# A change to a kernel

A Trainium2 kernel in raw Bass. Each change is traced through the code before it is run; then its result is given, and at the end why.

## The inputs

From the reference program:

~~~python
D_MODEL = 1024
BATCH = 1
SEQ = 512
DEPTH = 1
DEC_BATCH = 8
DEC_SEQ = 1
PAST_LEN = 2048
PAGE_SIZE = 128
N_META = 16
GLA_HEADS = 4
GLA_DK = 64
GLA_DV = 128
GLA_LOWRANK = 16
GLA_GATE_TAU = 16.0
GLA_CHUNK = 64
SWA_HEADS = 8
SWA_KV_HEADS = 2
SWA_HEAD_DIM = 64
SWA_GROUP = SWA_HEADS // SWA_KV_HEADS
WINDOW = 128
SWA_BLOCK = 128
NUM_BUCKETS = 32
MAX_DISTANCE = 128
N_EXPERTS = 32
TOP_K = 4
D_FF = 1024
SWIGLU_ALPHA = 1.702
SWIGLU_LIMIT = 7.0
MOE_BLOCK = 128
RMS_EPS = 1e-6
GLA_QK = GLA_HEADS * GLA_DK
GLA_V = GLA_HEADS * GLA_DV
SWA_Q = SWA_HEADS * SWA_HEAD_DIM
SWA_KV = SWA_KV_HEADS * SWA_HEAD_DIM
MIX_WIDTH = GLA_V + SWA_Q
IN_SIZES = (GLA_QK, GLA_QK, GLA_V, GLA_V, GLA_LOWRANK, SWA_Q, SWA_KV, SWA_KV)
D_IN = GLA_QK * 2 + GLA_V * 2 + GLA_LOWRANK + SWA_Q + SWA_KV * 2
kernel_name = "hymba_gla_swa_sink_moe_step"
_drawn_inputs = setup_inputs
def setup_inputs(seed: int = 0) -> dict:
    key = jax.random.key(seed)
    ks = iter(jax.random.split(key, 32))
    f32 = jnp.float32
    def nrm(shape, scale=1.0):
        return jax.random.normal(next(ks), shape, f32) * scale
    def gain(shape):
        return 1.0 + nrm(shape, 0.1)
    return {
        "x_prompt": nrm((BATCH, SEQ, D_MODEL)),
        "x_sample": nrm((DEC_BATCH, DEC_SEQ, D_MODEL)),
        "state_gla": nrm((DEPTH, DEC_BATCH, GLA_HEADS, GLA_DK, GLA_DV)),
        "cache_swa_k": nrm((DEPTH, DEC_BATCH, WINDOW, SWA_KV_HEADS, SWA_HEAD_DIM)),
        "cache_swa_v": nrm((DEPTH, DEC_BATCH, WINDOW, SWA_KV_HEADS, SWA_HEAD_DIM)),
        "meta_tokens": nrm((N_META, D_MODEL)),
        "rel_bias_table": nrm((NUM_BUCKETS, SWA_HEADS), 0.5),
        "g_mix": gain((DEPTH, D_MODEL)),
        "w_in": nrm((DEPTH, D_MODEL, D_IN), D_MODEL ** -0.5),
        "w_a_up": nrm((DEPTH, GLA_LOWRANK, GLA_QK), GLA_LOWRANK ** -0.5),
        "b_a": nrm((DEPTH, GLA_QK), 0.1),
        "g_gla_out": gain((DEPTH, GLA_DV)),
        "g_swa_out": gain((DEPTH, SWA_Q)),
        "attn_sinks": nrm((DEPTH, SWA_HEADS), 0.5),
        "w_out": nrm((DEPTH, MIX_WIDTH, D_MODEL), MIX_WIDTH ** -0.5),
        "g_ffn": gain((DEPTH, D_MODEL)),
        "w_router": nrm((DEPTH, D_MODEL, N_EXPERTS), D_MODEL ** -0.5),
        "b_router": nrm((DEPTH, N_EXPERTS), 0.01),
        "w_up": nrm((DEPTH, N_EXPERTS, D_MODEL, 2 * D_FF), D_MODEL ** -0.5),
        "b_up": nrm((DEPTH, N_EXPERTS, 2 * D_FF), 0.01),
        "w_down": nrm((DEPTH, N_EXPERTS, D_FF, D_MODEL), D_FF ** -0.5),
        "b_down": nrm((DEPTH, N_EXPERTS, D_MODEL), 0.01),
        "g_final": gain((D_MODEL,)),
    }
def setup_inputs(seed=0):
    import zlib
    import numpy as np
    out = dict(_drawn_inputs(seed))
    spreads = {}
    factors = {'attn_sinks': 8.0, 'b_up': 8.0, 'b_down': 8.0}
    for name, (base, spread) in spreads.items():
        noise = np.random.default_rng([zlib.crc32(name.encode()), seed]).standard_normal(out[name].shape)
        drawn = base * np.exp(spread * noise) if base else spread * noise
        out[name] = jnp.asarray(drawn.astype(out[name].dtype))
    for name, factor in factors.items():
        out[name] = (out[name] * factor).astype(out[name].dtype)
    return out
~~~

## The kernel

This version passes the check below. Parts that the changes do not touch are left out, as marked.

~~~python
import math
from contextlib import ExitStack
import concourse.bass as bass
from concourse import mybir
F32 = mybir.dt.float32
F32R = mybir.dt.float32r
BF16 = mybir.dt.bfloat16
I32 = mybir.dt.int32
U32 = mybir.dt.uint32
ALU = mybir.AluOpType
ACT = mybir.ActivationFunctionType
AX = mybir.AxisListType.X
P = 128
D = 1024
KT = D // P
SEQ, META, NS = 512, 16, 8
SMALL = META + NS
PT = SEQ // P
NTILE = PT + 1
T = SMALL + SEQ
HALF = T // 2
TOK = SEQ + NS
GH, DK, DV, LOWRANK, CHUNK = 4, 64, 128, 16, 64
QH, KVH, HD, WIN = 8, 2, 64, 128
NE, TOPK, FF = 32, 4, 1024
ALPHA, LIMIT, EPS, TAU = 1.702, 7.0, 1e-6, 16.0
BUCKETS = 32
GQ, GK, GV = 0, GH * DK, 2 * GH * DK
GR = GV + GH * DV
GA = GR + GH * DV
SQ = GA + LOWRANK
SK = SQ + QH * HD
SV = SK + KVH * HD
DIN = SV + KVH * HD
MASKED = -1e30
SUB = 64
MAXBLK = NE + TOK * TOPK // SUB
BLKS = MAXBLK + 2
EXTRA = (TOK - 1) // SUB
FAR = 65536.0
UNIT = 2048
UPU, DNU = 8, 4
UPB = UPU + DNU
HF = D // 2
SQRT_HD = HD ** -0.5
NVEC = 2 * KT + 2
SLOT = [9, 11, 10, 5, 6, 0, 1, 2, 3, 4, 7, 8]
def moe_layer(nc, x_prompt, x_sample, state_gla, cache_k, cache_v, meta, bias_tab, g_mix, w_in, w_a_up, b_a,
              g_gla, g_swa, sinks, w_out, g_ffn, w_router, b_router, w_up, b_up, w_down, b_down, g_final,
              bucket_hot, y_p, y_s, st_p, ck_p, cv_p, st_s, ck_s, cv_s):
    xn_dram = nc.dram_tensor("expert_inputs", (TOK, D), F32, kind="Internal").ap()
    slot_dram = nc.dram_tensor("slot_outputs", (TOK * TOPK, D), F32, kind="Internal").ap()
    xn_halves = xn_dram.rearrange("t (h x) -> (t h) x", h=2)
    slot_halves = slot_dram.rearrange("s (h x) -> (s h) x", h=2)
    skew_dram = nc.dram_tensor("bias_rows", (P, QH * 3 * P), F32, kind="Internal").ap()
    rows = [SMALL] + [P] * PT
    cols = [(0, SMALL)] + [(SMALL + P * i, SMALL + P * (i + 1)) for i in range(PT)]
    with ExitStack() as ctx:
        def sem(name):
            return ctx.enter_context(nc.semaphore(name))
        base = (nc.sbuf_base + 31) // 32 * 32
        room = (nc.sbuf_usable_end - base) // 32 * 32
        ctx.enter_context(nc.sbuf_tensor("arena", [P, (room - 64) // 4], F32))
        class Region:
            def __init__(self, start, end):
                self.at, self.end = start, end
            def __call__(self, name, shape, dt=F32):
                n = math.prod(shape[1:]) * (2 if dt == BF16 else 4)
                t = nc.alloc_sbuf_tensor_at(name, list(shape), dt, offset=base + self.at)
                self.at += (n + 31) // 32 * 32
                assert self.at <= self.end, (name, self.at, self.end)
                return t
# ... lines 73 to 75 left out
        END = room - 64
        keep = Region(KEEP0, END)
# ... lines 78 to 82 left out
        gates = keep("gates", [P, NTILE, TOPK])
        blk_expert = keep("blk_expert", [P, BLKS])
        blk_start = keep("blk_start", [P, BLKS])
        blk_row = keep("blk_row", [1, 2 * BLKS + 1], I32)
        expert_of_row = keep("expert_of_row", [P, 1])
        hit = keep("hit", [P, NTILE, 2, SUB], BF16)
        sel_up = keep("sel_up", [P, SUB], BF16)
        sel_dn = keep("sel_dn", [P, SUB], BF16)
        shifted = keep("shifted", [P, NTILE])
        slot_cols = keep("slot_cols", [P, NTILE, 8], BF16)
        found = keep("found", [P, 2])
        far_half = keep("far_half", [P, 1])
        row_idx = keep("row_idx", [P, 1], I32)
        out_idx = keep("out_idx", [P, 1], I32)
        out_idx_all = keep("out_idx_all", [P, BLKS], I32)
        R = Region(RAW0, SPL0)
        raw = R("raw", [P, UPB, UNIT])
        R = Region(SPL0, SPL0 + KT * T * 4)
        x_rows = R("x_rows", [P, HF])
        xT = R("xT", [P, UPU, SUB])
        aT = R("aT", [P, DNU, 2, SUB])
        aT_last = R("aT_last", [P, DNU, 2, SUB])
        act_g = R("act_g", [P, HF])
        act_s = R("act_s", [P, HF])
        act_l = R("act_l", [P, HF])
        y_rows = R("y_rows", [P, HF])
        R = Region(RAW0, SPL0)
        t_slots = [R(f"t_slots{i}", [P, TOPK, D]) for i in range(NTILE)]
        R = Region(SPL0 + KT * T * 4, WORK0 - 4 * D)
        g_final_bc = R("g_final_bc", [P, D])
        t_sq = R("t_sq", [P, D])
        t_diag = R("t_diag", [P, NTILE, 2, P])
        t_eps = R("t_eps", [P, 1])
        t_stat = R("t_stat", [P, NTILE, 4])
        R = Region(RAW0, SPL0)
        w_a_cols = R("w_a_cols", [P, KT, SV - GA])
        w_b_cols = R("w_b_cols", [P, KT, GV])
        w_c_cols = R("w_c_cols", [P, KT, GA - GV])
        w_d_cols = R("w_d_cols", [P, KT, DIN - SV])
# ... lines 122 to 124 left out
        R = Region(SPL0, KEEP0)
# ... lines 126 to 136 left out
        B = Region(gla0 + 3 * 2 * T * 4, R.at)
# ... lines 138 to 159 left out
        before = R("before", [P, P], BF16)
# ... lines 161 to 173 left out
        B = Region(SPL0, SPL0 + KT * T * 4)
# ... lines 175 to 177 left out
        B = Region(gla0, gla0 + 3 * 2 * T * 4)
        gla_state = B("gla_state", [P, 9, 2, DV])
        k_diag = Region(RAW0, RAW0 + UNIT * 4)("k_diag", [SMALL, NS, 2 * P])
        B = Region(RAW0, w_ab_end)
        w_out_sb = B("w_out_sb", [P, KT, D])
        xr = B("xr", [P, D])
        B = Region(w_c0, x_at)
# ... lines 185 to 194 left out
        B = Region(x_at + D * 4, SPL0)
# ... lines 196 to 208 left out
        B = Region(tables_at, SPL0 + KT * T * 4)
# ... lines 210 to 225 left out
        ps = ctx.enter_context(nc.psum_tensor("ps", [P, 8, 512], F32))
# ... lines 227 to 252 left out
        h2T_psum, h2T_ready, lg_psum, top_ready, gate_exp, routed = (
            sem("h2T_psum"), sem("h2T_ready"), sem("lg_psum"), sem("top_ready"), sem("gate_exp"), sem("routed"))
        pos_psum, over_made, over_psum, table_made = sem("pos_psum"), sem("over_made"), sem("over_psum"), sem("table_made")
        order_made, order_psum = sem("order_made"), sem("order_psum")
        mixer_left = sem("mixer_left")
        landed = [sem(f"landed{j}") for j in range(UPB)]
        rows_asked, weights_asked = sem("rows_asked"), sem("weights_asked")
        up_used, dn_used = sem("up_used"), sem("dn_used")
        hit_ready, list_psum, idx_ready, gathered = sem("hit_ready"), sem("list_psum"), sem("idx_ready"), sem("gathered")
        out_idx_ready, y_free = sem("out_idx_ready"), sem("y_free")
        xT_ready, x0_psum = sem("xT_ready"), sem("x0_psum")
        sel_up_ready, sel_dn_ready, up_bias_done, dn_bias_done = (
            sem("sel_up_ready"), sem("sel_dn_ready"), sem("up_bias_done"), sem("dn_bias_done"))
        g_ready, up_read, sigm_ready, a_ready = sem("g_ready"), sem("up_read"), sem("sigm_ready"), sem("a_ready")
        aT_ready = sem("aT_ready")
        y_ready, scattered = sem("y_ready"), sem("scattered")
        t_loaded, t_diags, t_pairs = [sem(f"t_loaded{t}") for t in range(NTILE)], sem("t_diags"), sem("t_pairs")
        t_rest_loaded, T_REST = ld_x, [48] + [32] * PT
        ld_gfinal, t_summed, t_root, t_y, t_stored = sem("ld_gfinal"), sem("t_summed"), sem("t_root"), sem("t_y"), sem("t_stored")
        dve_own, act_own, pool_own = sem("dve_own"), sem("act_own"), sem("pool_own")
        def bc(ap, axis, shape):
            return ap.unsqueeze(axis).to_broadcast(list(shape))
        def head(h):
            return slice(DK * (h % 2), DK * (h % 2) + DK), h // 2
        COLP = ([("ga", w_a_cols, 0), ("sk", w_a_cols, SK - GA), ("z0", None, 0), ("z1", None, P)]
                + [(f"sq{j}", w_a_cols, SQ - GA + j * P) for j in range(4)]
                + [("gk0", w_b_cols, GK), ("gk1", w_b_cols, GK + P), ("gq0", w_b_cols, GQ), ("gq1", w_b_cols, GQ + P)])
        NCOLP = 2 * len(COLP)
        NZ = 8
        NROWP = 2 + 3 * PT
        QUAD = [slice(32 * i, 32 * i + SMALL) for i in range(4)]
        LOADED_SAMPLE, LOADED_SMALL = 5 * 16, 7 * 16
        def state_bank(c):
            return 7 if c % 2 == 0 else (4 if c == 7 else 6)
        class Own:
            def __init__(self, eng, s, start=0):
                self.eng, self.s, self.start, self.n = eng, s, start, 0
            def step(self, ins):
                ins.then_inc(self.s, 1)
                self.n += 1
                return ins
            def settle(self):
                self.eng.wait_ge(self.s, self.start + self.n)
            def do(self, ins):
                self.step(ins)
                self.settle()
        NCONST = 20 + 4 * NTILE
        def pair_bank(t):
            return 2 * (t % 3)
        NB_ROW = blk_row[0:1, 2 * BLKS:2 * BLKS + 1]
        def block_count(e):
            return e.value_load(NB_ROW, min_val=NE, max_val=MAXBLK)
        def expert(e, b):
            if isinstance(b, int) and b == 0:
                return 0
            at = slice(b, b + 1) if isinstance(b, int) else bass.ds(b, 1)
            return e.value_load(blk_row[0:1, at], min_val=0, max_val=NE - 1)
        def is_new(e, b):
            at = slice(BLKS + b, BLKS + b + 1) if isinstance(b, int) else bass.ds(b + BLKS, 1)
            return e.value_load(blk_row[0:1, at], min_val=0, max_val=1)
        def column(b):
            return slice(b, b + 1) if isinstance(b, int) else bass.ds(b, 1)
        block = ctx.enter_context(nc.Block())
        @block.gpsimd
        def _(pool):
# ... lines 318 to 371 left out
            pool.wait_ge(mix_ready, NTILE)
            pool.wait_ge(o_psum, NTILE)
            own.do(pool.memset(x_rows[:], 0.0))
            pool.sem_inc(y_free, 1)
            pool.wait_ge(h2_stored, 16 * NTILE)
            last_row = pool.to_reg(2 * TOK - 1)
            last_out = pool.to_reg(2 * TOK * TOPK - 1)
            def gather(b):
                pool.wait_ge(idx_ready, b + 1)
                if not (isinstance(b, int) and b == 0):
                    pool.wait_ge(xT_ready, 16 * b)
                pool.sem_inc(rows_asked, 1)
                pool.indirect_dma_start(x_rows[:], None, xn_halves,
                                        bass.IndirectOffsetOnAxis(ap=row_idx[:, 0:1], axis=0),
                                        bounds_check=last_row, oob_is_err=False).then_inc(gathered, 16)
            def scatter(b):
                pool.wait_ge(y_ready, b + 2)
                pool.wait_ge(out_idx_ready, b + 1)
                pool.sem_inc(rows_asked, 1)
                pool.indirect_dma_start(slot_halves, bass.IndirectOffsetOnAxis(ap=out_idx[:, 0:1], axis=0),
                                        y_rows[:], None, bounds_check=last_out,
                                        oob_is_err=False).then_inc(scattered, 16)
            gather(0)
            pool.wait_ge(mixer_left, 4)
            gather(1)
            pool.wait_ge(table_made, 1)
            nb = block_count(pool)
            with pool.Fori(1, nb) as b:
                gather(b + 1)
                scatter(b - 1)
                pool.wait_ge(scattered, 16 * b)
                pool.sem_inc(y_free, 1)
            scatter(nb - 1)
            pool.memset(t_slots[0][0:META, :, :], 0.0).then_inc(t_cleared, 1)
        @block.sync
        def _(sp):
            def load_up(e, j, cond):
                src = w_up[0, column(e)].rearrange("a (p c) n -> c p (a n)", c=UPU)[j]
                if cond is None:
                    sp.dma_start(raw[:, SLOT[j], :], src).then_inc(landed[j], 16)
                else:
                    sp.sem_inc(weights_asked, 1)
                    sp.dma_start(raw[:, SLOT[j], :], src, cond=cond).then_inc(landed[j], 16)
            def load_down(e, j, cond):
                src = w_down[0, column(e)].rearrange("a (p c r) n -> c p (a r n)", c=DNU, r=2)[j]
                if cond is None:
                    sp.dma_start(raw[:, SLOT[UPU + j], :], src).then_inc(landed[UPU + j], 16)
                else:
                    sp.sem_inc(weights_asked, 1)
                    sp.dma_start(raw[:, SLOT[UPU + j], :], src, cond=cond).then_inc(landed[UPU + j], 16)
            sp.dma_start(x_sb[0:META, 0, :], meta).then_inc(ld_x[0], 16)
            sp.dma_start(x_sb[META:SMALL, 0, :], x_sample.rearrange("b s d -> (b s) d")).then_inc(ld_x[0], 16)
# ... lines 424 to 469 left out
            for t in range(NTILE):
# ... lines 471 to 486 left out
                sp.wait_ge(h2_ready, t + 1)
                sp.dma_start(xn_dram[first:first + n, :], h2[lo:lo + n, :]).then_inc(h2_stored, 16)
                if t < PT:
                    sp.dma_start(xr[:], x_prompt[0, P * t:P * t + P, :]).then_inc(ld_xr, 16)
# ... lines 491 to 500 left out
            for j in range(UPU):
                sp.wait_ge(up_used, j + 1)
                load_up(e_up, j, new_up)
            sp.dma_start(g_final_bc[:], g_final.rearrange("(a n) -> a n", a=1).to_broadcast([P, D])).then_inc(ld_gfinal, 16)
            with sp.Fori(2, nb) as b:
                e_up, new_up = expert(sp, b), is_new(sp, b)
                e_dn, new_dn = expert(sp, b - 1), is_new(sp, b - 1)
                for j in range(UPU):
                    sp.wait_ge(up_used, UPU * b + (j + 1 - UPU))
                    load_up(e_up, j, new_up)
                for j in range(DNU):
                    sp.wait_ge(dn_used, DNU * b + (j + 1))
                    load_down(e_dn, j, new_dn)
            e_dn, new_dn = expert(sp, nb - 1), is_new(sp, nb - 1)
            for j in range(DNU):
                sp.wait_ge(dn_used, DNU * nb + (j + 1))
                load_down(e_dn, j, new_dn)
            parts = [(NS, META, SEQ)] + [(P, 0, P * i) for i in range(PT)]
            sp.wait_ge(scattered, 16 * nb)
            for t, (n, first_row, token) in enumerate(parts):
                slots = slot_dram[TOPK * token:TOPK * (token + n), :].rearrange("(p k) n -> p k n", k=TOPK)
# ... lines 522 to 529 left out
        def _(act):
# ... lines 531 to 538 left out
            for t in range(NTILE):
# ... lines 540 to 542 left out
                act.wait_ge(x_rstd, t + 1)
                act.activation(x_sb[0:r, t, :], x_sb[0:r, t, :], ACT.Copy, scale=stat[0:r, 10 + t:11 + t]).then_inc(hn_ready, 1)
            act.wait_ge(skew_psum, 1)
            for i in range(2):
# ... lines 547 to 593 left out
            def roots(t):
                r = rows[t]
                act.wait_ge(m_var, t + 1)
                act.activation(norm[0:r, 8:13], norm[0:r, 0:5], ACT.Sqrt).then_inc(m_root, 1)
# ... lines 598 to 611 left out
            def take_gv(t):
                act.wait_ge(rowp_psum, 3 * t)
                act.activation(gv[:, t, :], ps[:, 4, :], ACT.Copy).then_inc(gv_copied, 1)
            def take_gate(t):
                act.wait_ge(rowp_psum, 3 * t + 1)
                act.activation(gate[:, t, :], ps[:, 5, :], ACT.Sigmoid).then_inc(sig_made, 1)
            def take_sv(t):
                act.wait_ge(rowp_psum, 3 * t + 2)
                act.activation(sv[:, t, :], ps[:, 6, 0:P], ACT.Copy).then_inc(sv_copied, 1)
            take_gv(1)
            take_gate(1)
            for hf in range(2):
                act.wait_ge(ksT_psum, hf + 1)
                act.activation(kT_s[:, 4 * hf:4 * hf + 4, :], ps[:, hf, :].rearrange("p (b j) -> p b j", b=4),
                               ACT.Copy).then_inc(ksT_copied, 1)
            take_sv(1)
            act.wait_ge(s_shifted, 1)
# ... lines 629 to 636 left out
            def softmax(t):
                act.wait_ge(max_ready, t)
                w0 = P - META if t == 1 else 0
                for h in range(QH):
                    act.activation(probs[:, h, w0:2 * P], probs[:, h, w0:2 * P], ACT.Exp, bias=soft[:, 1, h:h + 1],
                                   accum_out=soft[:, 2, h:h + 1]).then_inc(exp_done, 1)
                act.activation(soft[:, 3, :], soft[:, 3, :], ACT.Exp).then_inc(exp_done, 1)
            def move_pT(t):
                for q in range(4):
                    g, part = q // 2, q % 2
                    n = META if t == 1 and part == 0 else P
                    act.wait_ge(pT_psum, 4 * (t - 1) + q + 1)
                    act.activation(pT[0:n, q, :, :], ps[0:n, 4 + part, :].rearrange("p (h q) -> p h q", h=4),
                                   ACT.Copy).then_inc(pT_copied, 1)
            def x2_rms(t):
                r = rows[t]
                if t == 0:
                    act.wait_ge(out_psum, 1)
                    for i in range(4):
                        act.activation(h2[0:SMALL, 256 * i:256 * i + 256], ps[QUAD[i], 6, 0:256], ACT.Copy).then_inc(small_out, 1)
                act.wait_ge(x2_var, t + 1)
                act.activation(norm[0:r, 25:26], norm[0:r, 24:25], ACT.Sqrt).then_inc(x2_root, 1)
            def finish(t):
                r = rows[t]
                for hf in range(2):
                    act.wait_ge(h2T_psum, 2 * t + hf + 1)
                    act.activation(mixT[:, 4 * hf:4 * hf + 4, 0:r],
                                   ps[:, 4 + hf, :].rearrange("p (k q) -> p k q", k=4)[:, :, 0:r], ACT.Copy).then_inc(h2T_ready, 1)
                act.wait_ge(top_ready, t + 1)
                act.activation(norm[0:r, 32:36], top_v[0:r, 0:TOPK], ACT.Exp, bias=norm[0:r, 40:41],
                               accum_out=norm[0:r, 41:42]).then_inc(gate_exp, 1)
            for t in range(NTILE):
                if t < PT:
                    softmax(t + 1)
                x2_rms(t)
                if t < PT:
                    move_pT(t + 1)
                    roots(t + 1)
                finish(t)
            act.drain().then_inc(mixer_left, 1)
            def sigmoid(b):
                act.wait_ge(g_ready, b + 1)
                act.activation(act_s[:], act_g[:], ACT.Sigmoid, scale=ALPHA).then_inc(sigm_ready, 1)
            def y_out(b):
                act.wait_ge(dn_used, DNU * b + 3 * DNU)
                act.wait_ge(y_free, b + 1)
                act.activation(y_rows[:], ps[:, 2, :], ACT.Copy).then_inc(y_ready, 1)
            act.sem_inc(y_ready, 1)
            act.wait_ge(x0_psum, 1)
            for h in range(2):
                act.activation(xT[SUB * h:SUB * h + SUB], ps[0:SUB, 3:5, :].rearrange("p a (c h s) -> p h (a c) s", c=4, h=2)[:, h],
                               ACT.Copy).then_inc(xT_ready, 8)
            sigmoid(0)
            act.wait_ge(table_made, 1)
            nb = block_count(act)
            with act.Fori(1, nb) as b:
                sigmoid(b)
                y_out(b - 1)
            y_out(nb - 1)
            for t in range(NTILE):
                for k in range(2):
                    act.activation(t_diag[:, t, k, :], ident[:], ACT.Copy, scale=gates[:, t, 2 + k:3 + k]).then_inc(t_diags, 1)
            for t in range(NTILE):
                r = rows[t]
                act.wait_ge(t_summed, t + 1)
                own.do(act.activation(t_sq[0:r, :], t_x2[t][0:r, :], ACT.Square, accum_out=t_stat[0:r, t, 0:1]))
                act.activation(t_stat[0:r, t, 1:2], t_stat[0:r, t, 0:1], ACT.Sqrt, scale=1.0 / D, bias=t_eps[0:r, :]).then_inc(t_root, 1)
        @block.vector
        def _(dve):
            own = Own(dve, dve_own)
            step, settle, do = own.step, own.settle, own.do
            junk = v_gate[:, NTILE - 1].rearrange("p a n -> p (a n)")
            def x_variance(t):
                r = rows[t]
                dve.wait_ge(ld_x[t], 32 if t == 0 else 16)
                do(dve.tensor_tensor_reduce(junk[0:r, :], x_sb[0:r, t, :], x_sb[0:r, t, :], 1.0, 0.0, ALU.mult, ALU.add,
                                            stat[0:r, t:t + 1]))
                do(dve.tensor_scalar(stat[0:r, t:t + 1], stat[0:r, t:t + 1], 1.0 / D, EPS, ALU.mult, ALU.add))
                dve.sem_inc(x_var, 1)
            def x_inverse(t):
                r = rows[t]
                dve.wait_ge(x_root, t + 1)
                dve.reciprocal(stat[0:r, 10 + t:11 + t], stat[0:r, 5 + t:6 + t]).then_inc(x_rstd, 1)
            def take_hT(t):
                a, z = cols[t]
                for hf in range(2):
                    dve.wait_ge(hT_psum, 2 * t + hf + 1)
                    dve.tensor_tensor(hT[:, 4 * hf:4 * hf + 4, a:z],
                                      ps[:, 4 + (2 * t + hf) % 4, :].rearrange("p (k q) -> p k q", k=4)[:, :, 0:z - a],
                                      bc(g_mixT[:, 4 * hf:4 * hf + 4], 2, [P, 4, z - a]), ALU.mult).then_inc(hT_ready, 1)
# ... lines 727 to 773 left out
            def take_gates(t):
                dve.wait_ge(sig_made, t + 1)
                dve.tensor_tensor(gate[:, t, :], ps[:, 5, :], gate[:, t, :], ALU.mult).then_inc(gate_made, 1)
# ... lines 777 to 841 left out
            def mask_gla(t):
                dve.wait_ge(a_psum, t)
                for i in range(2):
                    dve.tensor_tensor(a_gla[:, i:GH:2, :], ps[:, 2 + i, 0:256].rearrange("p (h q) -> p h q", h=2),
                                      bc(same_chunk[:], 1, [P, 2, P]), ALU.mult).then_inc(a_masked, 1)
            def take_gla(t):
                r = rows[t]
                bank = 2 if t else 0
                dst = mix if t else mix_small
                dve.wait_ge(o_psum, t + 1)
                if t:
                    dve.wait_ge(mixT_psum, 2 * t)
                for i in range(2):
                    dve.tensor_copy(dst[0:r, 0:D // 2].rearrange("p (h v) -> p h v", h=GH)[:, i:GH:2, :],
                                    ps[0:r, bank + i, 256:512].rearrange("p (h v) -> p h v", h=2)).then_inc(o_copied, 1)
# ... lines 857 to 874 left out
            def take_attention(t):
                dve.wait_ge(exp_done, (QH + 1) * t)
                do(dve.tensor_tensor(soft[:, 0, :], soft[:, 2, :], soft[:, 3, :], ALU.add))
                do(dve.reciprocal(soft[:, 0, :], soft[:, 0, :]))
                dve.wait_ge(pv_psum, t)
                for g in range(KVH):
                    step(dve.tensor_tensor(
                        mix[:, D // 2 + 256 * g:D // 2 + 256 * g + 256].rearrange("p (h x) -> p h x", h=4),
                        ps[:, g, :].rearrange("p (h x) -> p h x", h=4)[:, :, HD * g:HD * g + HD],
                        bc(soft[:, 0, 4 * g:4 * g + 4], 2, [P, 4, HD]), ALU.mult))
                settle()
                dve.sem_inc(pv_copied, 1)
            def gla_variance(t):
                r = rows[t]
                scratch = a_gla[0:r].rearrange("p h q -> p (h q)") if t else var_small[:]
                src = mix if t else mix_small
                dve.wait_ge(o_copied, 2 * t + 2)
                do(dve.tensor_tensor(scratch, src[0:r, 0:D // 2], src[0:r, 0:D // 2], ALU.mult))
                do(dve.tensor_reduce(norm[0:r, 0:4], scratch.rearrange("p (h v) -> p h v", h=GH), AX, ALU.add))
            def variances(t):
                r = rows[t]
                scratch = a_gla[0:r].rearrange("p h q -> p (h q)") if t else var_small[:]
                src = mix if t else mix_small
                do(dve.tensor_tensor_reduce(scratch, src[0:r, D // 2:D], src[0:r, D // 2:D], 1.0, 0.0, ALU.mult, ALU.add,
                                            norm[0:r, 4:5]))
                step(dve.tensor_scalar(norm[0:r, 0:4], norm[0:r, 0:4], 1.0 / DV, EPS, ALU.mult, ALU.add))
                step(dve.tensor_scalar(norm[0:r, 4:5], norm[0:r, 4:5], 1.0 / (QH * HD), EPS, ALU.mult, ALU.add))
                settle()
                dve.sem_inc(m_var, 1)
            def make_mix(t):
                r = rows[t]
                dve.wait_ge(m_root, t + 1)
                do(dve.reciprocal(norm[0:r, 16:21], norm[0:r, 8:13]))
                for h in range(GH):
                    m = (mix if t else mix_small)[0:r, DV * h:DV * h + DV]
                    step(dve.scalar_tensor_tensor(m, m, norm[0:r, 16 + h:17 + h], gate[0:r, t, DV * h:DV * h + DV],
                                                  ALU.mult, ALU.mult))
                m = (mix if t else mix_small)[0:r, D // 2:D]
                step(dve.tensor_scalar(m, m, norm[0:r, 20:21], None, ALU.mult))
                settle()
                dve.sem_inc(mix_ready, 1)
            def take_mixT(t):
                r = rows[t]
                for hf in range(2):
                    dve.wait_ge(mixT_psum, 2 * t + hf + 1)
                    if t:
                        dve.wait_ge(lg_psum, t)
                    dve.tensor_tensor(mixT[:, 4 * hf:4 * hf + 4, 0:r],
                                      ps[:, 4 + hf, :].rearrange("p (k q) -> p k q", k=4)[:, :, 0:r],
                                      bc(g_outT[:, 4 * hf:4 * hf + 4], 2, [P, 4, r]), ALU.mult).then_inc(mixT_ready, 1)
# ... lines 925 to 945 left out
            def choose(t):
                r = rows[t]
                dve.wait_ge(lg_psum, t + 1)
                lg = ps[0:r, 7, 0:NE]
                do(dve.max(top_v[0:r, :], lg))
                step(dve.max_index(top_i[0:r, :], top_v[0:r, :], lg))
                step(dve.tensor_scalar(norm[0:r, 40:41], top_v[0:r, 0:1], -1.0, None, ALU.mult))
                settle()
                dve.sem_inc(top_ready, 1)
# ... lines 955 to 1007 left out
            def compare():
                everywhere = [P, NTILE, 2, SUB]
                dve.tensor_tensor(hit[:], slots_row[:, 0:SUB].unsqueeze(1).unsqueeze(1).to_broadcast(everywhere),
                                  shifted[:].unsqueeze(2).unsqueeze(2).to_broadcast(everywhere), ALU.is_equal).then_inc(hit_ready, 1)
            def find_first(o):
                o.step(dve.tensor_copy(shifted[:].unsqueeze(2), pos_table[:, :, 0:1]))
                o.step(dve.tensor_copy(slot_cols[:, :, 6:7], slot_rank[:, :, 0:1]))
                o.settle()
                compare()
            def find_slots(o, b):
                e = expert(dve, b)
                o.step(dve.tensor_scalar(shifted[:].unsqueeze(2), pos_table[:, :, column(e)], blk_start[:, column(b)], None,
                                         ALU.subtract))
                o.step(dve.tensor_copy(slot_cols[:, :, 6:7], slot_rank[:, :, column(e)]))
                o.settle()
                compare()
            def indices(o, b):
                dve.wait_ge(list_psum, b + 1)
                if not (isinstance(b, int) and b == 0):
                    dve.wait_ge(gathered, 16 * b)
                o.do(dve.tensor_reduce(found[:], ps[:, 5, 0:8].rearrange("p (a c) -> p a c", a=2), AX, ALU.add))
                dve.tensor_scalar(row_idx[:], found[:, 0:1], far_half[:], None, ALU.add).then_inc(idx_ready, 1)
                o.step(dve.tensor_scalar(out_idx_all[:, column(b)], found[:, 1:2], far_half[:], None, ALU.add))
                o.settle()
# ... lines 1032 to 1089 left out
            dve.wait_ge(mixer_left, 4)
            def pick_outputs(b):
                dve.wait_ge(y_free, b + 1)
                dve.tensor_copy(out_idx[:], out_idx_all[:, column(b)]).then_inc(out_idx_ready, 1)
            def select(dst, b, s):
                dve.tensor_tensor(dst[:], expert_of_row[:].to_broadcast([P, SUB]), blk_expert[:, column(b)].to_broadcast([P, SUB]),
                                  ALU.is_equal).then_inc(s, 1)
            def clamp(b):
                dve.wait_ge(up_used, UPU * b + UPU)
                dve.tensor_scalar(act_g[:], ps[:, 0, :], LIMIT, None, ALU.min).then_inc(g_ready, 1)
                dve.tensor_scalar(act_l[:], ps[:, 1, :], LIMIT, -LIMIT, ALU.min, ALU.max).then_inc(up_read, 1)
            def swiglu(o, b):
                dve.wait_ge(up_read, b + 1)
                o.do(dve.scalar_tensor_tensor(act_l[:], act_l[:], 1.0, act_g[:], ALU.add, ALU.mult))
                dve.wait_ge(sigm_ready, b + 1)
                dve.tensor_tensor(act_g[:], act_l[:], act_s[:], ALU.mult).then_inc(a_ready, 1)
            def turn(dst_at, src_at, done):
                for side in range(2):
                    for group in range(2):
                        rows_in = slice(SUB * side + 32 * group, SUB * side + 32 * group + 32)
                        for parity in range(2):
                            rows_out = slice(SUB * side + 32 * parity, SUB * side + 32 * parity + 32)
                            dve.transpose(dst_at(rows_out, group), src_at(rows_in, parity)).then_inc(done, 1)
            def turn_x(b, part):
                n = UPU // 2
                dve.wait_ge(gathered, 16 * b + 16)
                dve.wait_ge(up_used, UPU * b + (n * (part + 1) - UPU))
                turn(lambda p, group: xT[p, n * part:n * part + n, 32 * group:32 * group + 32],
                     lambda p, parity: x_rows[p].rearrange("p (q r c) -> p q c r", q=2, c=UPU)[:, parity, n * part:n * part + n], xT_ready)
            def turn_a(b, dst):
                dve.wait_ge(a_ready, b + 1)
                turn(lambda p, group: dst[p, :, :, 32 * group:32 * group + 32],
                     lambda p, parity: act_g[p].rearrange("p (q r c t) -> p q c t r", q=2, c=DNU, t=2)[:, parity], aT_ready)
            find_slots(own, 1)
            indices(own, 1)
            dve.wait_ge(up_bias_done, 1)
            select(sel_up, 1, sel_up_ready)
            select(sel_dn, 0, sel_dn_ready)
            dve.wait_ge(list_psum, 2)
            find_slots(own, 2)
            turn_x(1, 0)
            clamp(0)
            swiglu(own, 0)
            turn_x(1, 1)
            before_loop = own.n
            nb = block_count(dve)
            with dve.Fori(1, nb) as b:
                STEPS = 5
                o = Own(dve, dve_own, b * STEPS + (before_loop - STEPS))
                indices(o, b + 1)
                dve.wait_ge(up_bias_done, b + 1)
                select(sel_up, b + 1, sel_up_ready)
                find_slots(o, b + 2)
                dve.wait_ge(dn_used, DNU * b + DNU)
                turn_a(b - 1, aT)
                turn_x(b + 1, 0)
                dve.wait_ge(aT_ready, 8 * b)
                clamp(b)
                swiglu(o, b)
                turn_x(b + 1, 1)
                pick_outputs(b - 1)
                dve.wait_ge(dn_bias_done, b)
                select(sel_dn, b, sel_dn_ready)
                assert o.n == STEPS, o.n
            own = Own(dve, dve_own, nb * STEPS + (before_loop - STEPS))
            step, do, settle = own.step, own.do, own.settle
            turn_a(nb - 1, aT_last)
            pick_outputs(nb - 1)
            do(dve.memset(t_eps[:], EPS))
            def last_norm(t):
                r = rows[t]
                dve.wait_ge(t_root, t + 1)
                do(dve.reciprocal(t_stat[0:r, t, 2:3], t_stat[0:r, t, 1:2]))
                dve.wait_ge(ld_gfinal, 16)
                dve.scalar_tensor_tensor(t_x2[t][0:r, :], t_x2[t][0:r, :], t_stat[0:r, t, 2:3], g_final_bc[0:r, :], ALU.mult,
                                         ALU.mult).then_inc(t_y, 1)
            for t in range(NTILE):
# ... lines 1167 to 1180 left out
        def _(pe):
# ... lines 1182 to 1235 left out
            def row_product(t, w, c0, n, bank):
                a, z = cols[t]
                for k in range(KT):
                    ins = mm(ps[:, bank, 0:n], hT[:, k, a:z], w[:, k, c0:c0 + n], start=(k == 0), stop=(k == KT - 1))
                ins.then_inc(rowp_psum, 1)
            def values(t):
                pe.wait_ge(gv_copied, t)
                row_product(t, w_c_cols, 0, GH * DV, 4)
            def gate_rows(t):
                pe.wait_ge(sv_copied, 1)
                pe.wait_ge(gate_made, t)
                row_product(t, w_c_cols, GH * DV, GH * DV, 5)
            def swa_values(t):
                pe.wait_ge(sv_copied, t)
                pe.wait_ge(state_made, 2 * t - 1)
                row_product(t, w_d_cols, 0, P, 6)
            def state_products(p):
                if p:
                    pe.wait_ge(state_made, 2 * p - 1)
                    pe.wait_ge(gv_copied, p + 1)
                    pe.wait_ge(sv_copied, min(p + 1, PT))
                for c in ((0,) if p == 0 else (2 * p - 1, 2 * p)):
                    t, r0, n = (0, 0, META) if c == 0 else (p, CHUNK * ((c - 1) % 2), CHUNK)
                    for h in range(GH):
                        part, pair = head(h)
                        ins = mm(ps[part, state_bank(c), DV * pair:DV * pair + DV], ks_rows[r0:r0 + n, t, pair, part],
                                 gv[r0:r0 + n, t, DV * h:DV * h + DV], start=True, stop=True)
                ins.then_inc(kv_psum, 1)
# ... lines 1264 to 1348 left out
            def gla_weights(t):
                pe.wait_ge(max_ready, t)
                a, z = cols[t]
                for h in range(GH):
                    part, pair = head(h)
                    ins = mm(ps[:, 2 + h % 2, P * pair:P * pair + P], kd[part, pair, a:z], qd[part, pair, a:z], start=True, stop=True)
                ins.then_inc(a_psum, 1)
# ... lines 1356 to 1368 left out
            def attend(t):
                def turn(g):
                    for part in range(2):
                        q = 4 * (t - 1) + 2 * g + part
                        c0, n = (P - META, META) if t == 1 and part == 0 else (P * part, P)
                        if g:
                            pe.wait_ge(pT_copied, q - 1)
                        for i in range(4):
                            ins = pe.transpose(ps[0:n, 4 + part, P * i:P * i + P], probs[:, 4 * g + i, c0:c0 + n], ident[:])
                        ins.then_inc(pT_psum, 1)
                def weigh(g):
                    pe.wait_ge(pT_copied, 4 * (t - 1) + 2 * g + 2)
                    n = META if t == 1 else P
                    for i in range(4):
                        dst = ps[:, g, P * i:P * i + P]
                        mm(dst, pT[0:n, 2 * g, i, :], sv[0:n, t - 1, :], start=True, stop=False)
                        ins = mm(dst, pT[:, 2 * g + 1, i, :], sv[:, t, :], start=False, stop=True)
                    return ins
# ... lines 1387 to 1424 left out
            def turn_h2(t):
                r = rows[t]
                pe.wait_ge(h2_ready, t + 1)
                for hf in range(2):
                    for k in range(4):
                        ins = pe.transpose(ps[:, 4 + hf, P * k:P * k + r], h2[0:r, P * (4 * hf + k):P * (4 * hf + k + 1)],
                                           ident[0:r, 0:r])
                    ins.then_inc(h2T_psum, 1)
            def router(t):
                r = rows[t]
                mm(ps[0:r, 7, 0:NE], ones_f[0:1, 0:r], b_row[:], start=True, stop=False)
                for k in range(KT):
                    pe.wait_ge(h2T_ready, 2 * t + k // 4 + 1)
                    ins = mm(ps[0:r, 7, 0:NE], mixT[:, k, 0:r], w_router_sb[:, k, :], start=False, stop=(k == KT - 1))
                ins.then_inc(lg_psum, 1)
            score(1)
            for t in range(NTILE):
# ... lines 1442 to 1448 left out
                router(t)
            def find(b):
                pe.wait_ge(hit_ready, b + 1)
                for t in range(NTILE):
                    ins = mm(ps[:, 5, 0:8], hit[:, t].rearrange("p u s -> p (u s)"), slot_cols[:, t, :], start=(t == 0),
                             stop=(t == NTILE - 1))
                ins.then_inc(list_psum, 1)
            pe.wait_ge(routed, NTILE)
            for t in range(NTILE + 1):
# ... lines 1458 to 1468 left out
            ins.then_inc(over_psum, 1)
            pe.wait_ge(gathered, 16)
            for c in range(UPU):
                ins = pe.transpose(ps[0:SUB, 3 + c // 4, P * (c % 4):P * (c % 4) + P], x_rows[:, c:HF:UPU], ident[:])
            ins.then_inc(x0_psum, 1)
            pe.drain().then_inc(mixer_left, 1)
            pe.wait_ge(mixer_left, 4)
            def bias(bank, c0, sel):
                for i in range(2):
                    ins = mm(ps[SUB * i:SUB * i + SUB, bank, :], sel[:], bias_parts[:, c0 + HF * i:c0 + HF * i + HF], start=True,
                             stop=False)
                return ins
            def up(b):
                pe.wait_ge(sel_up_ready, b + 1)
                if not (isinstance(b, int) and b == 0):
                    pe.wait_ge(up_read, b)
                bias(0, 0, sel_up)
                bias(1, FF, sel_up).then_inc(up_bias_done, 1)
                pe.wait_ge(xT_ready, 16 * b + 16)
                for j in range(UPU):
                    pe.wait_ge(landed[j], 16 * b + 16)
                    for bank in range(2):
                        for i in range(2):
                            c = FF * bank + HF * i
                            ins = mm(ps[SUB * i:SUB * i + SUB, bank, :], xT[:, j, :],
                                     raw[:, SLOT[j], c:c + HF], start=False, stop=(j == UPU - 1))
                    ins.then_inc(up_used, 1)
                    if j == 0:
                        find(b + 1)
            def down(b, aT):
                pe.wait_ge(sel_dn_ready, b + 1)
                pe.wait_ge(y_ready, b + 1)
                bias(2, 2 * FF, sel_dn).then_inc(dn_bias_done, 1)
                pe.wait_ge(aT_ready, 8 * b + 8)
                for j in range(DNU):
                    pe.wait_ge(landed[UPU + j], 16 * b + 16)
                    for r in range(2):
                        for i in range(2):
                            ins = mm(ps[SUB * i:SUB * i + SUB, 2, :], aT[:, j, r, :],
                                     raw[:, SLOT[UPU + j], D * r + HF * i:D * r + HF * i + HF], start=False,
                                     stop=(j == DNU - 1 and r == 1))
                    ins.then_inc(dn_used, 1)
            pe.sem_inc(dn_used, 2 * DNU)
            up(0)
# ... lines 1513 to 1517 left out
            down(nb - 1, aT_last)
            pe.wait_ge(y_ready, nb + 1)
            for i in range(6):
                mm(ps[:, 7, :], ident[:], xT[:].rearrange("p k q -> p (k q)"), start=True, stop=True)
# ... lines 1522 to 1533 left out
_INS = ["x_prompt", "x_sample", "state_gla", "cache_swa_k", "cache_swa_v", "meta_tokens", "rel_bias_table", "g_mix",
        "w_in", "w_a_up", "b_a", "g_gla_out", "g_swa_out", "attn_sinks", "w_out", "g_ffn", "w_router", "b_router",
        "w_up", "b_up", "w_down", "b_down", "g_final"]
_OUTS = [(1, SEQ, D), (NS, 1, D), (1, 1, GH, DK, DV), (1, 1, WIN, KVH, HD), (1, 1, WIN, KVH, HD), (1, NS, GH, DK, DV),
         (1, NS, WIN, KVH, HD), (1, NS, WIN, KVH, HD)]
def _bucket(dist):
    exact = BUCKETS // 2
    if dist < exact:
        return dist
    return min(exact + int(math.log(dist / exact) / math.log(WIN / exact) * (BUCKETS - exact)), BUCKETS - 1)
def kernel(**inputs):
# ... lines 1545 to 1550 left out
    for name in _INS:
        a = _np.ascontiguousarray(inputs[name])
        arrays[f"in_{name}_dram"] = a
        args.append(nc.dram_tensor(f"in_{name}_dram", a.shape, _mybir.dt.from_np(a.dtype), kind="ExternalInput").ap())
# ... lines 1555 to 1558 left out
    args.append(nc.dram_tensor("in_bucket_dram", hot.shape, F32, kind="ExternalInput").ap())
    for i, shape in enumerate(_OUTS):
        args.append(nc.dram_tensor(f"out_{i}_dram", shape, F32, kind="ExternalOutput").ap())
# ... lines 1562 to 1565 left out
~~~

## The check

Each version is built for the chip and then run in the instruction-level simulator with its race detector on. The run must end, and the outputs must be finite and agree with the reference within bounds. A version can fail by a data race, a semaphore race, a deadlock, NaN or inf, wrong values, a read of memory that it has not written, or a refusal by the build. The simulator fills memory that was never written with NaN and refuses most reads of bytes that still belong to an earlier tile.

## Change 1, to the kernel above

~~~diff
--- before.py
+++ after.py
@@ -35,7 +35,7 @@
 MASKED = -1e30
 SUB = 64
 MAXBLK = NE + TOK * TOPK // SUB
-BLKS = MAXBLK + 2
+BLKS = MAXBLK + 3
 EXTRA = (TOK - 1) // SUB
 FAR = 65536.0
 UNIT = 2048
@@ -109,6 +109,7 @@
         R = Region(RAW0, SPL0)
         t_slots = [R(f"t_slots{i}", [P, TOPK, D]) for i in range(NTILE)]
         R = Region(SPL0 + KT * T * 4, WORK0 - 4 * D)
+        x_hold = R("x_hold", [P, HF])
         g_final_bc = R("g_final_bc", [P, D])
         t_sq = R("t_sq", [P, D])
         t_diag = R("t_diag", [P, NTILE, 2, P])
@@ -259,7 +260,7 @@
         rows_asked, weights_asked = sem("rows_asked"), sem("weights_asked")
         up_used, dn_used = sem("up_used"), sem("dn_used")
         hit_ready, list_psum, idx_ready, gathered = sem("hit_ready"), sem("list_psum"), sem("idx_ready"), sem("gathered")
-        out_idx_ready, y_free = sem("out_idx_ready"), sem("y_free")
+        out_idx_ready, y_free, x_held = sem("out_idx_ready"), sem("y_free"), sem("x_held")
         xT_ready, x0_psum = sem("xT_ready"), sem("x0_psum")
         sel_up_ready, sel_dn_ready, up_bias_done, dn_bias_done = (
             sem("sel_up_ready"), sem("sel_dn_ready"), sem("up_bias_done"), sem("dn_bias_done"))
@@ -378,8 +379,13 @@
             last_out = pool.to_reg(2 * TOK * TOPK - 1)
             def gather(b):
                 pool.wait_ge(idx_ready, b + 1)
-                if not (isinstance(b, int) and b == 0):
-                    pool.wait_ge(xT_ready, 16 * b)
+                if isinstance(b, int):
+                    if b == 1:
+                        pool.wait_ge(x0_psum, 1)
+                    if b > 1:
+                        pool.wait_ge(x_held, b - 1)
+                else:
+                    pool.wait_ge(x_held, b - 1)
                 pool.sem_inc(rows_asked, 1)
                 pool.indirect_dma_start(x_rows[:], None, xn_halves,
                                         bass.IndirectOffsetOnAxis(ap=row_idx[:, 0:1], axis=0),
@@ -394,13 +400,16 @@
             gather(0)
             pool.wait_ge(mixer_left, 4)
             gather(1)
+            gather(2)
             pool.wait_ge(table_made, 1)
             nb = block_count(pool)
-            with pool.Fori(1, nb) as b:
-                gather(b + 1)
+            gather(3)
+            scatter(0)
+            with pool.Fori(2, nb) as b:
+                gather(b + 2)
+                pool.wait_ge(scattered, 16 * b - 16)
+                pool.sem_inc(y_free, 1)
                 scatter(b - 1)
-                pool.wait_ge(scattered, 16 * b)
-                pool.sem_inc(y_free, 1)
             scatter(nb - 1)
             pool.memset(t_slots[0][0:META, :, :], 0.0).then_inc(t_cleared, 1)
         @block.sync
@@ -674,6 +683,10 @@
                     roots(t + 1)
                 finish(t)
             act.drain().then_inc(mixer_left, 1)
+            def hold(b):
+                act.wait_ge(gathered, 16 * b + 16)
+                act.wait_ge(xT_ready, 16 * b)
+                act.activation(x_hold[:], x_rows[:], ACT.Copy).then_inc(x_held, 1)
             def sigmoid(b):
                 act.wait_ge(g_ready, b + 1)
                 act.activation(act_s[:], act_g[:], ACT.Sigmoid, scale=ALPHA).then_inc(sigm_ready, 1)
@@ -686,11 +699,14 @@
             for h in range(2):
                 act.activation(xT[SUB * h:SUB * h + SUB], ps[0:SUB, 3:5, :].rearrange("p a (c h s) -> p h (a c) s", c=4, h=2)[:, h],
                                ACT.Copy).then_inc(xT_ready, 8)
+            hold(1)
             sigmoid(0)
+            hold(2)
             act.wait_ge(table_made, 1)
             nb = block_count(act)
             with act.Fori(1, nb) as b:
                 sigmoid(b)
+                hold(b + 2)
                 y_out(b - 1)
             y_out(nb - 1)
             for t in range(NTILE):
@@ -1111,42 +1127,44 @@
                             rows_out = slice(SUB * side + 32 * parity, SUB * side + 32 * parity + 32)
                             dve.transpose(dst_at(rows_out, group), src_at(rows_in, parity)).then_inc(done, 1)
             def turn_x(b, part):
-                n = UPU // 2
-                dve.wait_ge(gathered, 16 * b + 16)
-                dve.wait_ge(up_used, UPU * b + (n * (part + 1) - UPU))
-                turn(lambda p, group: xT[p, n * part:n * part + n, 32 * group:32 * group + 32],
-                     lambda p, parity: x_rows[p].rearrange("p (q r c) -> p q c r", q=2, c=UPU)[:, parity, n * part:n * part + n], xT_ready)
+                early = 6
+                first, last = ((0, early), (early, UPU))[part]
+                dve.wait_ge(x_held, b)
+                dve.wait_ge(up_used, UPU * b + (last - UPU))
+                turn(lambda p, group: xT[p, first:last, 32 * group:32 * group + 32],
+                     lambda p, parity: x_hold[p].rearrange("p (q r c) -> p q c r", q=2, c=UPU)[:, parity, first:last], xT_ready)
             def turn_a(b, dst):
                 dve.wait_ge(a_ready, b + 1)
                 turn(lambda p, group: dst[p, :, :, 32 * group:32 * group + 32],
                      lambda p, parity: act_g[p].rearrange("p (q r c t) -> p q c t r", q=2, c=DNU, t=2)[:, parity], aT_ready)
             find_slots(own, 1)
             indices(own, 1)
+            find_slots(own, 2)
+            indices(own, 2)
             dve.wait_ge(up_bias_done, 1)
             select(sel_up, 1, sel_up_ready)
             select(sel_dn, 0, sel_dn_ready)
-            dve.wait_ge(list_psum, 2)
-            find_slots(own, 2)
+            find_slots(own, 3)
             turn_x(1, 0)
             clamp(0)
+            turn_x(1, 1)
             swiglu(own, 0)
-            turn_x(1, 1)
             before_loop = own.n
             nb = block_count(dve)
             with dve.Fori(1, nb) as b:
                 STEPS = 5
                 o = Own(dve, dve_own, b * STEPS + (before_loop - STEPS))
-                indices(o, b + 1)
+                dve.wait_ge(dn_used, DNU * b + DNU)
+                turn_a(b - 1, aT)
+                indices(o, b + 2)
                 dve.wait_ge(up_bias_done, b + 1)
                 select(sel_up, b + 1, sel_up_ready)
-                find_slots(o, b + 2)
-                dve.wait_ge(dn_used, DNU * b + DNU)
-                turn_a(b - 1, aT)
+                find_slots(o, b + 3)
                 turn_x(b + 1, 0)
                 dve.wait_ge(aT_ready, 8 * b)
                 clamp(b)
+                turn_x(b + 1, 1)
                 swiglu(o, b)
-                turn_x(b + 1, 1)
                 pick_outputs(b - 1)
                 dve.wait_ge(dn_bias_done, b)
                 select(sel_dn, b, sel_dn_ready)
@@ -1493,8 +1511,11 @@
                             ins = mm(ps[SUB * i:SUB * i + SUB, bank, :], xT[:, j, :],
                                      raw[:, SLOT[j], c:c + HF], start=False, stop=(j == UPU - 1))
                     ins.then_inc(up_used, 1)
-                    if j == 0:
-                        find(b + 1)
+                    if isinstance(b, int):
+                        if j in (1, 5):
+                            find(b + 1 + j // 5)
+                    elif j == 3:
+                        find(b + 2)
             def down(b, aT):
                 pe.wait_ge(sel_dn_ready, b + 1)
                 pe.wait_ge(y_ready, b + 1)
~~~

### Trace

1. Hunks in order.
 - `BLKS = MAXBLK + 3`: widens `blk_expert`, `blk_start`, `blk_row`, `out_idx_all`.
 - `x_hold` `[P, HF]` F32 goes first in the Region from `SPL0 + KT * T * 4` to `WORK0 - 4 * D`, 2048 bytes, ahead of `g_final_bc`.
 - New semaphore `x_held`.
 - Pool `gather`: the wait on `xT_ready` becomes `x0_psum` for b = 1 and `x_held >= b - 1` after.
 - Pool order: gathers 1, 2, 3, then `scatter(0)`, then a loop from 2 with `gather(b + 2)`, a `scattered` wait, `y_free`, `scatter(b - 1)`.
 - Scalar: `hold(b)` copies `x_rows` to `x_hold`; calls `hold(1)`, `hold(2)`, `hold(b + 2)`.
 - Vector: `turn_x` reads `x_hold`, split 6 and 2; `indices` and `find_slots` run one block further ahead; `turn_a` moves to the loop's head; `turn_x` part 1 precedes `swiglu`.
 - Tensor: `find` is called at j = 1 and j = 5 for an int b, at j = 3 in the loop.

2. The `find` counts. `find(b)` waits `hit_ready >= b + 1`. `up(0)` calls find(1) at j = 1 and, since 5 // 5 = 1, find(2) at j = 5. A loop `up(b)` calls find(b + 2), so b = 1 gives find(3). find(0) comes before. The printed lines show `up(0)`; the loop is left out (1513 to 1517), taken as a loop over `up(b)` and `down(b - 1)`. The list is consecutive.

3. `hit` and `slot_cols` overwritten while find reads? `find_first` makes hit 1. `find_slots(own, 1)` writes `shifted` and `slot_cols`; that prologue order is unchanged. `find_slots(own, 2)` now follows `indices(own, 1)`, whose `list_psum >= 2` means find(1) finished. `find_slots(own, 3)` follows `indices(own, 2)`, which waits `list_psum >= 3`. In the loop `find_slots(o, b + 3)` follows `indices(o, b + 2)`, which waits `list_psum >= b + 3`, that is find(b + 2). All closed. The removed `dve.wait_ge(list_psum, 2)` is subsumed.

4. Bank 5 columns 0:8: find(b + 1) must not overwrite before `indices(b)` reads. find(2) waits `hit_ready >= 3`, made by the `compare` in `find_slots(own, 2)`, which is behind the settled reduce of `indices(own, 1)`. Bank 5 is therefore ordered by the `hit_ready` chain.

5. `row_idx` reuse. `indices(b)` waits `gathered >= 16 * b`, so gather(b - 1) is complete. For b = 2 that is 32: gathers 0 and 1. gather(1) waits `idx_ready >= 2`, `x0_psum >= 1` and `mixer_left >= 4`; Tensor's drain follows `x0_psum` and Vector waits for the same 4 before this code. No cycle. `indices(o, 3)` at b = 1 waits `gathered >= 48`, gather(2), which waits `x_held >= 1`, `hold(1)`. `hold(1)` waits `gathered >= 32` and `xT_ready >= 16`, supplied by the Scalar copies before it (2 × 8). Closed.

6. `x_rows` reuse. gather(1) overwrites the rows that Tensor transposed for block 0; `x0_psum` is on the last transpose and PE matmuls complete in order. Can gather(1) start while hold(0) reads? There is no hold(0). gather(b) waits `x_held >= b - 1`: hold(1) to hold(b - 1) make b - 1 increments, so hold(b - 1) has read. hold(b) waits for gather(b), `16 * b + 16`, and no later gather can be issued before it. Unconditional `gathered` waits are thus exact, one DMA in flight.

7. `x_hold` reuse. `hold(b)` waits `xT_ready >= 16 * b`. Each `turn` issues 2 × 2 × 2 = 8 transposes, two parts 16 a block, plus 16 for block 0. hold(2) waits 32: both parts of `turn_x(1)`. Closed. `turn_x(b)` waits `x_held >= b`, hold(b). hold(b + 1) needs turn_x(b) finished, so the copy cannot be replaced early.

8. Part shapes. `first:last` is 0:6 with `up_used >= 8b - 2`, and 6:8 with `up_used >= 8b`. Transposes take `xT[p, 0:6, 32]` against a source `c` 0:6 by r of 32, 32 partitions by 192 elements, where 128 ran before. The source view is `[:, parity, 0:6]`, axes c then r, 6 blocks of 32; free dims divide by 32. Six chunks of 32 are legal by the same reasoning as four. `xT[:, 0:6]` is overwritten when block b - 1's j = 5 has finished (8(b-1) + 6 = 8b - 2). Closed.

9. Does the Vector reach `turn_x(b, 1)` early enough? `turn_x(1, 0)` waits `up_used >= 6`. `up(0)` calls find(2) at j = 5 after incrementing `up_used` to 6, and find(2) needs `hit_ready >= 3`, made earlier by `find_slots(own, 2)`. But `indices(own, 2)` waits `list_psum >= 3`, find(2), after j = 5 of `up(0)`, which only needs weights `landed`. The initial loads of lines 471 to 486 are left out; `up_bias_done` and `sel_up` for 0 come earlier too. No dependence on Vector after `find_slots(own, 2)`. Closed.

10. The loop on Vector, b = 1. `dn_used >= 8`: Tensor's `sem_inc(dn_used, 2 * DNU)` gives 8. `turn_a(0)` waits `a_ready >= 1`, from `swiglu(own, 0)`. `indices(o, 3)` waits `list_psum >= 4`: find(3), called inside `up(1)` at j = 3. `up(1)` waits `sel_up_ready >= 2` (prologue select), `up_read >= 1` (clamp(0)), `xT_ready >= 32` (both turn_x(1)), and weights. find(3) waits `hit_ready >= 4`, `find_slots(own, 3)`. Vector then waits `up_bias_done >= 2`, already past. `turn_x(2, 0)` waits `x_held >= 2`: hold(2) on Scalar, after `sigmoid(0)`, which needs clamp(0). Good.
 Weights: `up(1)` needs `landed`, issued by SP after `up_used`, with a prologue using `e_up`. SP's `load_down` in the loop waits `dn_used >= DNU * b + j + 1`; `down(b - 1)` presumably follows `up(b)`, needing `aT_ready`, which is now earlier.

11. Is `act_g` safe? `turn_a(b - 1)` reads `act_g` and `clamp(b)` writes after `aT_ready >= 8 * b`. Closed. `aT` overwritten: `turn_a(b - 1, aT)` waits `dn_used >= DNU * b + DNU`; counting 8 initial, that means down(b - 2) is done. Closed.

12. Scalar loop b: `sigmoid(b)` waits `g_ready >= b + 1`; `hold(b + 2)` waits `gathered >= 16b + 48` and `xT_ready >= 16b + 32`; then `y_out(b - 1)`. hold(3) at b = 1 needs gather(3) and both parts of `turn_x(2)`. `turn_x(2, 1)` waits `up_used >= 16`, the end of `up(1)`, and sits before `swiglu(1)`; `clamp(1)` waits 16 too. gather(3) on Pool waits `idx_ready >= 4` (indices 3) and `x_held >= 2`, and precedes `scatter(0)`. Closed for b = 1.

13. Pool b = 2: gather(4) waits `idx_ready >= 5`, `indices(o, 4)` at Vector b = 2, and `x_held >= 3`, hold(3). Vector b = 2 passes `dn_used >= 12`: down(0), which needs `y_ready >= 1` (Scalar's `sem_inc`), `sel_dn_ready >= 1`, `aT_ready >= 8`. But Vector b = 1 ends with `pick_outputs(0)`, `y_free >= 1`, from Pool's first `sem_inc`; then `dn_bias_done >= 1`, down(0). Good. `indices(o, 4)` waits `list_psum >= 5`, find(4) in `up(2)`, fed by `turn_x(2)`, and `gathered >= 64`, gather(3). Good.
 Then Pool waits `scattered >= 16`, from scatter(0), increments `y_free` to 2, and issues scatter(1), needing `y_ready >= 3` and `out_idx_ready >= 2`. scatter(0) needs `y_ready >= 2`: `y_out(0)`, after `dn_used >= 12` and `y_free >= 1`. `pick_outputs(1)` at Vector b = 2 waits `y_free >= 2`; gather(4) ahead of it needs, of this trip, only `indices(4)`, earlier in the same trip. Closed.

14. Steps and tail. A trip settles: `indices` 2, `find_slots` 2, `swiglu` 1, total 5. Prologue `before_loop` is own.n. Final `scatter(nb - 1)` needs `y_free`: `pick_outputs(nb - 1)` waits nb; Pool loop's last trip nb - 1 makes it nb (1 + nb - 2 + 1 = nb). `y_out(nb - 1)` waits nb too. SP's `scattered >= 16 * nb` is nb scatters. Closed.

15. Extra blocks at the end: gather issues up to nb + 1, `indices` up to nb + 1, `find_slots` up to nb + 2. Largest column is MAXBLK + 2, inside BLKS = MAXBLK + 3. `expert(dve, b)` asserts 0 to NE - 1; filling columns is in left-out lines written with BLKS presumably. `hold(nb + 1)` waits `xT_ready >= 16nb + 16`, `turn_x(nb)` in the last trip. Closed. Final gather(nb + 1) waits `x_held >= nb`, from hold(nb). Pool memset of `t_slots` lies in `raw`, not `x_rows`.

16. `x_hold` placement: its Region also holds `t_sq`, `t_diag` and `g_final_bc`, disjoint from it. Earlier tenants are mixer buffers. hold(1) writes after Scalar's own `mixer_left` drain, but is there a wait for all four? hold(1) waits `gathered >= 32`, gather(1), issued after Pool's `mixer_left >= 4`. That orders it. The tail's `g_final_bc` load is after `up_used` waits, past the mixer. The end assert gains 2048 bytes; WORK0 is not printed, so the total cannot be formed. `keep` grows by at most 32 bytes a table.

17. SBUF bytes: does the shift of `g_final_bc` up to 2048 further run into live buffers? `keep` begins at KEEP0; the Region ends at `WORK0 - 4 * D`, asserted.

18. Race on `out_idx_all`: `indices(b)` settles its write; `pick_outputs` follows on Vector. `out_idx` overwrite by `pick_outputs(b)` after `y_free >= b + 1`, granted after scatter(b - 1) landed. For b = 1, `y_free` 2 follows `scattered >= 16`. Closed.

19. `found` and PSUM collisions: bank 5 is written by find at j = 3 while Vector reads only after `list_psum`. Banks 3 and 4: Scalar reads them before hold(1). Bank 5 for find(2) at j = 5: `indices(1)` done. Closed.

20. Semaphore doubt: `xT_ready` gets 8s from Scalar and 1s from Vector. hold(1) waits 16 on Scalar's own increments; can Vector's `turn_x(1)` meet it? Those wait `x_held >= 1`, after hold(1). PE's wait 32 needs all. `xT` writes by Vector follow `up_used >= 6`, after `up(0)` saw 16. Closed.

21. Forecast: no fault is found. The riskiest access is hold(b + 2) refilling `x_hold` while `turn_x` reads it; `act.wait_ge(xT_ready, 16 * b)` closes it. Remaining risk lies in the left-out Region sizes and table fill.

Verdict before the run: it passes the check (chance of passing: 77 in 100).

### Result

The version deadlocked.

~~~text
DeadlockException: Deadlock detected!
simulate(): machine quiescent with 41 timeline(s) still parked — deadlock:
  core 0 I-1286: parked on SemWait { wait: SyncWait { sync_type: semaphore, id: 223, ant_name: Some("y_free"), wait_mode: sem_ge_reg, wait_value: None, wait_reg: Some("Activation_tmp_load_blk_row_57_1240") }, receive_overhead_ns: 8 }
  core 0 I-351: parked on SemWait { wait: SyncWait { sync_type: semaphore, id: 236, ant_name: Some("y_ready"), wait_mode: sem_ge_reg, wait_value: None, wait_reg: Some("Pool_tmp_347") }, receive_overhead_ns: 8 }
[cut]
~~~

## Trying a fix

The printed part of the message parks Activation on `y_free` against a register named for a load of `blk_row`, and Pool on `y_ready`; no values are printed and the list is cut. The former is likely `y_out(nb - 1)`, which waits `y_free >= nb`; the latter `scatter(nb - 1)`, which waits `y_ready >= nb + 1`. Pool increments `y_free` once before the gathers. The old `Fori(1, nb)` added nb - 1. The new `with pool.Fori(2, nb) as b:` adds only nb - 2, and the peeled `scatter(0)` adds none, so the total is nb - 1. Step 14 added one too many. `pick_outputs(nb - 1)` starves too. With the waits of `y_out(nb - 1)` and `pick_outputs(nb - 1)` kept, a repair must supply the last increment after scatter nb - 2 has landed and before `scatter(nb - 1)`; any later place leaves the cycle.

~~~diff
--- before.py
+++ after.py
@@ -411,4 +411,6 @@
                 pool.sem_inc(y_free, 1)
                 scatter(b - 1)
+            pool.wait_ge(scattered, 16 * nb - 16)
+            pool.sem_inc(y_free, 1)
             scatter(nb - 1)
             pool.memset(t_slots[0][0:META, :, :], 0.0).then_inc(t_cleared, 1)
~~~

The loop leaves scatters 0 to nb - 2 issued, so `scattered` can reach 16 * nb - 16. The added increment makes `y_free` nb, which releases `y_out(nb - 1)` and `pick_outputs(nb - 1)`; their increments then admit the last scatter. The wait also keeps `y_rows` and `out_idx` intact until the previous scatter has landed. The remaining risk is a fault that the deadlock hid in the tail, where the buffers after `x_hold` have moved by 2048 bytes. Chance of passing: 88 in 100.

The patched version ran through, but was refused by a rule of the check.

~~~text
negative_wait: it waits on a semaphore against a negative constant, or a register that may be negative, for which a chip waits for ever: leave such a wait out: ['Pool_tmp_349']
~~~

### A second try, on top of the first

The first fault is gone: the patched version ran through. The patch fell short in form. The check names one register, `Pool_tmp_349`, that may be negative. It is likely the added `pool.wait_ge(scattered, 16 * nb - 16)`, since the last `y_ready` wait used `Pool_tmp_347` before and this wait now stands just ahead of it. With `nb` at least `NE` the value is 496 or more, but it is formed by a subtraction from a loaded count. The change had moved the `scattered` wait ahead of `scatter(b - 1)`, which leaves the last grant to be made outside the loop. A repair can make all nb grants without a negative constant. Waiting behind each scatter does so: 16 after `scatter(0)`, `16 * b` in the loop.

~~~diff
--- before.py
+++ after.py
@@ -406,11 +406,11 @@
             gather(3)
             scatter(0)
+            pool.wait_ge(scattered, 16)
+            pool.sem_inc(y_free, 1)
             with pool.Fori(2, nb) as b:
                 gather(b + 2)
-                pool.wait_ge(scattered, 16 * b - 16)
+                scatter(b - 1)
+                pool.wait_ge(scattered, 16 * b)
                 pool.sem_inc(y_free, 1)
-                scatter(b - 1)
-            pool.wait_ge(scattered, 16 * nb - 16)
-            pool.sem_inc(y_free, 1)
             scatter(nb - 1)
             pool.memset(t_slots[0][0:META, :, :], 0.0).then_inc(t_cleared, 1)
~~~

`y_free` gets 1 + 1 + (nb - 2) = nb, and each grant follows the landing of the scatter it stands for. No Pool wait on `scattered` keeps a negative constant. The gathers still run two blocks ahead through `x_hold`; only the scatter wait returns to its place behind the scatter. `gather(4)` now also waits for `scatter(0)`, which needs `hold(3)` and `y_out(0)`, neither behind `gather(4)`, so no cycle appears. A further rule of the check remains possible. Chance of passing: 93 in 100.

The patched version passed the check.

The run confirms that the patched version ends with right outputs and that the rule on negative waits is met; it was not run on a chip. The patch cures the fault. It gives up the overlap that the change had made: in the loop the next gather is now asked for only after the last scatter has landed. The two-block lookahead of the gathers through `x_hold` stays. That `Pool_tmp_349` was the added wait stays a reading: the second patch also removed the loop's own `16 * b - 16`, so the run does not tell which of the two was refused. The argument that no cycle appears also rests on Tensor's loop, lines 1513 to 1517, which are left out; there the run that passed is the evidence.

## Why change 1 failed

The rule is arithmetic in the code: a wait must not ask for more increments than are ever issued. Before the change, `pool.Fori(1, nb)` made nb − 1 grants, one behind each scatter but the last, and with the first grant they met the waits of `y_out(nb - 1)` and `pick_outputs(nb - 1)`.

The refusal of the first try comes from a rule of the check: a wait may not be made against a negative constant or a register that may be negative. Both Pool waits with a `- 16` would stay positive within their bounds, since `b` starts at 2 and `nb` is at least `NE`, so that refusal is no second deadlock. A grant placed behind its scatter needs no subtraction.

No schedule supplies the missing increment, so a chip would hang too (not run); the Trainium skill's page on debugging hangs lists an unsatisfiable set of semaphore waits as a usual cause.

The trace in hindsight. Step 14 went wrong: "Pool loop's last trip nb - 1 makes it nb (1 + nb - 2 + 1 = nb)". The sum counts one increment twice or invents a third source. Step 13 already held the pattern: trip b = 2 brings `y_free` to 2, so trip nb − 1 brings it to nb − 1, one short of `y_out(nb - 1)`.

The diff showed it as well: `scatter(0)` was peeled without a `scattered` wait and a `pool.sem_inc(y_free, 1)` of its own, and nothing was added before the final `scatter(nb - 1)`. The patched version puts that pair behind `scatter(0)`. Step 18 worked the grant out only for b = 1; its general statement that `y_free >= b + 1` is granted fails for b = nb − 1. Step 14's closing of SP's `scattered >= 16 * nb` fails with the last scatter, and step 21's claim of no fault fell with step 14.

To carry over. When a loop's start is moved and a trip is peeled, recount every semaphore incremented in the loop to its final total and compare it with the last wait after the loop on each engine.
